# A change to a kernel

A Trainium2 kernel in raw Bass. Each change is traced through the code before it is run; then its result is given, and at the end why.

## The inputs

From the reference program:

~~~python
D_MODEL = 1024
BATCH = 1
SEQ = 256
DEPTH = 1
CHUNK = 64
N_MEM = 256
EPS = 1e-6
SB_HEADS = 8
SB_HEAD_DIM = 64
SB_WIDTH = SB_HEADS * SB_HEAD_DIM
SB_Q_BLOCK = 128
GDN_HEADS = 4
GDN_HEAD_DIM = 128
GDN_WIDTH = GDN_HEADS * GDN_HEAD_DIM
CONV_WIDTH = 4
X_HEADS = 4
X_HEAD_DIM = D_MODEL // X_HEADS
PEER_HEADS = 8
PEER_KEYS = 128
PEER_EXPERTS = PEER_KEYS * PEER_KEYS
PEER_TOPK = 16
PEER_QDIM = 256
PEER_TOKEN_BLOCK = 128
IN_SPLIT_SIZES = (SB_WIDTH, SB_WIDTH, SB_WIDTH, GDN_WIDTH, GDN_WIDTH, GDN_WIDTH, GDN_WIDTH,
                  GDN_HEADS, GDN_HEADS, D_MODEL, D_MODEL)
IN_COLS = 3 * SB_WIDTH + 4 * GDN_WIDTH + 2 * GDN_HEADS + 2 * D_MODEL
GLA_HEADS = 4
GLA_DK = 128
GLA_DV = 128
GLA_LOWRANK = 16
GLA_TAU = 16.0
GLA_QK = GLA_HEADS * GLA_DK
GLA_V = GLA_HEADS * GLA_DV
SGU_GROUPS = 4
SGU_GROUP_DIM = 128
SGU_BLOCK = 128
SGU_W = SGU_GROUPS * SGU_GROUP_DIM
PEER_DKEY = 256
PEER_NKEYS = 128
PEER_EXPERTS_2 = PEER_NKEYS * PEER_NKEYS
def setup_inputs(seed=0):
    out = dict(first_inputs(seed))
    for name, value in second_inputs(seed + 1).items():
        if name != "x":
            out[name + "_2"] = value
    return out
def setup_inputs(seed=0):
    import zlib
    import numpy as np
    out = dict(_drawn_inputs(seed))
    spreads = {}
    factors = {'g_cross': 3.327,
     'g_mem': 2.79,
     'gla_norm_g_2': 67.424,
     'sgu_ln_g_2': 154.462,
     'sgu_ln_b_2': 156.218,
     'sgu_b_2': 74.261,
     'g_peer': 3.065,
     'norm2_g_2': 21.175}
    for name, (base, spread) in spreads.items():
        noise = np.random.default_rng([zlib.crc32(name.encode()), seed]).standard_normal(out[name].shape)
        drawn = base * np.exp(spread * noise) if base else spread * noise
        out[name] = __import__('jax').numpy.asarray(drawn.astype(out[name].dtype))
    for name, factor in factors.items():
        out[name] = (out[name] * factor).astype(out[name].dtype)
    return out
~~~

## The kernel

This version passes the check below. Parts that the changes do not touch are left out, as marked.

~~~python
import itertools
from contextlib import ExitStack
import concourse.bass as bass
from concourse import mybir
ALU = mybir.AluOpType
ACT = mybir.ActivationFunctionType
AX = mybir.AxisListType
F32 = mybir.dt.float32
F32R = mybir.dt.float32r
I32 = mybir.dt.int32
U32 = mybir.dt.uint32
P = 128
S = 256
NT = S // P
D = 1024
KD = D // P
BANK = 512
BANKS = 8
CH = 64
# ... lines 20 to 22 left out
SB_HEADS, SB_DIM = 8, 64
SB_W = SB_HEADS * SB_DIM
GH, GD = 4, 128
GW = GH * GD
# ... lines 27 to 29 left out
PH, TOPK, NK = 8, 16, 128
LOWRANK = 16
GLA_TAU = 16.0
RAW, SPLIT, PARTS = 4, 2, 2
# ... lines 34 to 53 left out
        self.sem, self.base, self.n = sem, 0, 0
    def up(self, by=1):
        self.n += by
        return by
    def at(self, k):
        return self.base + k
class Core:
    def __init__(self, nc, ctx):
        self.nc, self.ctx, self.signals, self.names = nc, ctx, {}, {}
        self.units, self.loaded, self.load_limit, self.query_slot, self.repeated = [], 0, 0, 0, set()
        self.used_at, self.high_parts, self.low_parts, self.reloads = {}, 0, 0, 0
        self.gains, self.gains_loaded, self.gains_used = [], 0, 0
        self.ps = ctx.enter_context(nc.psum_tensor("ps", [P, BANKS, BANK], F32))
# ... lines 67 to 70 left out
    def sb(self, name, shape, dt=F32, ctx=None, side=None):
        n = self.names[name] = self.names.get(name, 0) + 1
        name = name if n == 1 else f"{name}_{n}"
        return (ctx or self.ctx).enter_context(self.nc.sbuf_tensor(name, shape, dt, side=side))
# ... lines 75 to 81 left out
        self.XNT = tuple(self.sb(n, [P, KD, S], F32R, layer) for n in ("XNT_high", "XNT_low"))
# ... lines 83 to 161 left out
    def low(self, v, upto):
        while self.low_parts < upto:
            m, b = divmod(self.low_parts, PARTS)
            v.wait_ge(self.named("weights_high").sem, self.low_parts + 1)
            self.nc.vector.tensor_tensor(self.part(self.w_lo, m, b), self.raw_part(m, b), self.part(self.w_hi, m, b).bitcast(F32),
                                         ALU.subtract).then_inc(self.named("weights_low").sem, 1)
            self.low_parts += 1
# ... lines 169 to 173 left out
        self.K, self.src, self.units, self.dsts = K, src, units, dsts
# ... lines 175 to 179 left out
    def matmuls(self, pe, chunks):
        K = self.K
        ps, mm = K.ps, K.nc.tensor.matmul
        done = K.named("projected")
        for _n in range(min(chunks, CHUNKS * len(self.units) - self.chunk)):
            u, part = divmod(self.chunk, CHUNKS)
            m, (c, quarter) = self.units[u], divmod(part, CHUNKS // 2)
            hi, lo = K.split_weights(m)
            if part == 0 and u >= 2:
                pe.wait_ge(self.out.sem, self.out_base + u - 1)
            if c == 0 and quarter % 2 == 0:
                pe.wait_ge(K.named("weights_low").sem, PARTS * m + quarter // 2 + 1)
            for i in (2 * quarter, 2 * quarter + 1):
                for p, (w, x) in enumerate(((hi, self.src[0]), (hi, self.src[1]), (lo, self.src[0]))):
                    last = mm(ps[:, 6 + u % 2, c * S:(c + 1) * S], w[:, i, c * P:(c + 1) * P], x[:, i, :],
                              start=i == 0 and p == 0, stop=i == KD - 1 and p == 2)
            if part == CHUNKS - 1:
                last.then_inc(done.sem, done.up())
            self.chunk += 1
# ... lines 199 to 206 left out
        self.K, self.src, self.units, self.dst = K, src, units, dst
# ... lines 208 to 211 left out
    def matmuls(self, pe, chunks):
        K = self.K
        for _n in range(min(chunks, KD * len(self.units) - self.chunk)):
            u, i = divmod(self.chunk, KD)
            m = self.units[u][0]
            hi, lo = K.split_weights(m)
            if i == 0 and u >= 2:
                pe.wait_ge(self.out.sem, self.out.at(u - 1))
            if i % (KD // PARTS) == 0:
                pe.wait_ge(K.named("weights_low").sem, PARTS * m + i // (KD // PARTS) + 1)
            for p, (w, x) in enumerate(((hi, self.src[0]), (hi, self.src[1]), (lo, self.src[0]))):
                last = K.nc.tensor.matmul(K.ps[:, 6 + u % 2, 0:UNIT_COLS], x[:, i, P:2 * P], w[:, i, :],
                                          start=i == 0 and p == 0, stop=i == KD - 1 and p == 2)
            if i == KD - 1:
                last.then_inc(self.done.sem, self.done.up())
            self.chunk += 1
    def add(self, v):
        u = self.added
        c = self.units[u][1]
        v.wait_ge(self.done.sem, self.base + u + 1)
        self.K.nc.vector.tensor_tensor(self.dst[:, 1, c:c + UNIT_COLS], self.K.ps[:, 6 + u % 2, 0:UNIT_COLS], self.dst[:, 1, c:c + UNIT_COLS],
                                       ALU.add).then_inc(self.out.sem, self.out.up())
        self.added += 1
class Setup:
    def __init__(self, K, A):
        self.K, self.A = K, A
# ... lines 238 to 246 left out
        self.K.nc.gpsimd.affine_select(out=ap, in_=ap, compare_op=op, fill=fillv, base=base, pattern=pattern,
                                       channel_multiplier=channel).then_inc(self.chk.sem, self.chk.up())
    def first(self):
        K, A, nc = self.K, self.A, self.K.nc
        with nc.Block() as block:
            @block.sync
            def _(sp):
                x_in = K.named("x_in")
                sp.dma_start(K.X[:, :, :], A["x"].rearrange("(t p) d -> p t d", p=P)).then_inc(x_in.sem, x_in.up(16))
# ... lines 256 to 266 left out
    def loads(self, sp):
        K, A = self.K, self.A
# ... lines 269 to 283 left out
        K, nc, ps = self.K, self.K.nc, self.K.ps
# ... lines 285 to 290 left out
        K, nc, ps = self.K, self.K.nc, self.K.ps
# ... lines 292 to 296 left out
        K, sig = self.K, self.K.named("gate_exp")
# ... lines 298 to 300 left out
        K, chk, fill, keep, g = self.K, self.chk, self.fill, self.keep, self.K.nc.gpsimd
# ... lines 302 to 338 left out
def cols_jobs(K, units, src, dst, op, engine, arg=None, scale=1.0):
    out, c = [], 0
    for n in units:
        cols = K.units[n][2]
        for off in range(0, cols, UNIT_COLS):
            k = min(2, (cols - off) // P)
            d, a = dst, arg
            if len(dst.shape) == 3:
                d = dst[:, c:c + k, :]
                a = arg[:, c:c + k, :] if arg is not None else None
            out.append(("T", n, src, off, P, k, d, op, engine, a, scale))
            c += k
    return out
NORM_JOBS = [("N", None, None, 0, 0, 0, None, None, "V", None, 1.0)] * 2 * NT
def rows_jobs(K, units, src, dst, op, engine, scale=1.0, tiles=NT):
    out, c = [], 0
    for n in units:
        cols = K.units[n][2]
        out.append(("R", n, src, 0, cols, tiles, dst[:, 0:tiles, c:c + cols], op, engine, None, scale))
        c += cols
    return out
def stage_project(K, jobs, splits=(), split_waits={}, conv=None, norm_next=False, sigmoid=None, queries=None,
                  norm=None, extra=None, setup=None, ahead=0):
    nc = K.nc
    ps = K.ps
    done, e_act, e_vec, step, wlo, s_hi, s_lo, padded, taps, silu, gate = (K.named(n) for n in (
        "projected", "evacuated_act", "evacuated_vec", "evacuation_step", "weights_low",
        "operand_high", "operand_low", "conv_padded", "conv_taps", "conv_silu", "gate_sigmoid"))
# ... lines 367 to 371 left out
        both = n_at is not None and n_at[0] == n_at[1]
# ... lines 373 to 393 left out
        K.used_at[jobs[j][1]] = done.n + j + 1 - ahead
    merged_at = min((j for j, _i in split_waits), default=0)
    prefetch = last_unit + 1 if queries else min(last_unit + 2, K.load_limit)
    with nc.Block() as block:
# ... lines 398 to 423 left out
        def _(pe):
            for j, (kind, n, src, off, m, k, dst, op, e, arg, scale) in enumerate(jobs):
# ... lines 426 to 431 left out
                if kind == "N":
# ... lines 433 to 435 left out
                    for i in range(4):
                        last = nc.tensor.transpose(ps[:, bank_of(j), i * P:(i + 1) * P],
                                                   n_rows[:, T, (half * 4 + i) * P:(half * 4 + i + 1) * P], K.ident[:, :])
# ... lines 439 to 466 left out
        def _(act):
# ... lines 468 to 477 left out
            if sigmoid is not None:
                nc.scalar.activation(sigmoid, sigmoid, ACT.Sigmoid).then_inc(gate.sem, gate.up())
            for j, (kind, n, src, off, m, k, dst, op, e, arg, scale) in enumerate(jobs):
                if norm and n_at and j == n_at[0]:
                    if norm_arrived:
                        act.wait_ge(norm_arrived.sem, 16)
                    for T in range(1 if both else NT):
                        nc.scalar.activation(K.XN[:, T, :], n_src[:, T, :], ACT.Square, scale=float(D) ** -0.5,
# ... lines 486 to 502 left out
                if e == "A":
                    act.wait_ge(done.sem, done.at(j + 1 - ahead))
                    nc.scalar.activation(dst, bank(j), op, scale=scale).then_inc(e_act.sem, e_act.up())
# ... lines 506 to 516 left out
        def _(v):
# ... lines 518 to 525 left out
            def convolve(c0):
                raw, cv = conv[0], conv[1]
# ... lines 528 to 530 left out
                for j in range(TAPS):
                    for c in range(c0, c0 + 2):
                        tap = K.pcol[:, j * 3 * GH + c:j * 3 * GH + c + 1]
                        if j == 0:
                            nc.vector.tensor_scalar(cv[:, c, :], raw[:, c, j:j + S], tap, None,
                                                    ALU.mult).then_inc(taps.sem, taps.up())
                        else:
                            v.wait_ge(taps.sem, taps.n - 1)
                            nc.vector.scalar_tensor_tensor(out=cv[:, c, :], in0=raw[:, c, j:j + S], scalar=tap,
                                                           in1=cv[:, c, :], op0=ALU.mult,
                                                           op1=ALU.add).then_inc(taps.sem, taps.up())
            if not setup:
                K.low(v, PARTS * jobs[units_of[0]][1] + (PARTS if units_of[0] == 0 or ahead else 1))
            for j, (kind, n, src, off, m, k, dst, op, e, arg, scale) in enumerate(jobs):
# ... lines 545 to 569 left out
                if j in first:
                    K.low(v, min(PARTS * (n + 2), PARTS * prefetch))
                if e == "V":
                    v.wait_ge(done.sem, done.at(j + 1 - ahead))
                    if op == "scale":
                        nc.vector.tensor_scalar(dst, bank(j), scale, None, ALU.mult).then_inc(e_vec.sem, e_vec.up())
# ... lines 576 to 579 left out
                    else:
                        if sigmoid is not None:
                            v.wait_ge(gate.sem, gate.at(1))
# ... lines 583 to 593 left out
def stage_stick_breaking(K, qT, kT, v_rows, o_pair, fill):
    nc = K.nc
    ps = K.ps
    G = 4
    NG = SB_HEADS // G
    A, R = G * S, G * (S + P)
# ... lines 600 to 602 left out
    with ExitStack() as ctx, nc.Block() as block:
# ... lines 604 to 673 left out
        def _(act):
# ... lines 675 to 680 left out
            for g in range(NG):
                act.wait_ge(abs_out.sem, abs_out.at(2 * (g + 1)))
                ac.activation(lg[:, g, :], lg[:, g, :], ACT.Exp, scale=-1.0).then_inc(a_step.sem, a_step.up())
# ... lines 684 to 695 left out
            for g in range(NG):
                act.wait_ge(o_ps.sem, o_ps.at(g + 1))
                ac.activation(o_pair[0][:, 2 * g:2 * g + 2, :], ps[:, 2 * g:2 * g + 2, 0:S], ACT.Copy).then_inc(o_out.sem, o_out.up())
        @block.vector
        def _(v):
            ve = nc.vector
            for g in range(NG):
                if g == 0:
                    K.low(v, PARTS * (fill.units[1] + 1))
# ... lines 705 to 707 left out
            K.low(v, PARTS * (fill.units[2] + 1))
            K.low(v, PARTS * (fill.units[3] + 1))
            for g in range(NG):
                v.wait_ge(o_out.sem, o_out.at(g + 1))
                ve.tensor_tensor(o_pair[1][:, 2 * g:2 * g + 2, :], ps[:, 2 * g:2 * g + 2, 0:S],
                                 o_pair[0][:, 2 * g:2 * g + 2, :].bitcast(F32), ALU.subtract).then_inc(o_low.sem, o_low.up())
        @block.gpsimd
        def _(pool):
# ... lines 716 to 722 left out
            for g in range(NG):
                mask(sp_, g, sp_done.sem, sp_done.at(2 * (g + 1)), sp_masked)
# ... lines 725 to 731 stand in the diff
    NB = NT * GH
    with ExitStack() as ctx, nc.Block() as block:
        def sb(name, shape, dt=F32):
            return K.sb("gd_" + name, shape, dt, ctx)
        def pairs(t):
            return t[:, :, :, :].rearrange("p t h c -> p (t h) c")
# ... lines 738 to 742 left out
        last = fill.units[-1]
# ... lines 744 to 747 left out
        e_lo, e_up, m_lo, m_up = (sb(n, [P, NT, GH, CH]) for n in ("e_lo", "e_up", "m_lo", "m_up"))
# ... lines 749 to 755 left out
        q_, k_, v_ = (cv[:, GH * n:GH * (n + 1), :] for n in range(3))
        egq, oT = k_, v_
        rows_ps, rows_out, squares, norm_ps, norm_inv, k_n, q_n = (sg(n) for n in (
            "rows_psum", "rows_out", "gd_squares", "gd_norm_psum", "inv_std", "normed", "gd_q_normalised"))
        dt_added, gate_exp, softplus, g_step, g_ready, beta_step, beta_rdy, gb_ready = (sg(n) for n in (
            "decay_logits", "gate_exp", "softplus", "gd_g_step", "gd_g", "gd_beta_step", "gd_beta", "gd_g_spread"))
        cum_ps, gc_ps, gc_all, cum_out, col_exp, diff_rdy, expo, dec, gc_exp = (sg(n) for n in (
            "gd_cum_psum", "gd_cum_chunk_psum", "gd_cum_all_psum", "gd_cum", "cum_exp", "gd_difference", "gd_exponents", "decays", "gd_cum_all_exp"))
        gram_k, gram_q, masks, low_beta, A_rdy, qk_rdy, kt_ps, kt_out = (sg(n) for n in (
            "gd_gram_k", "gd_gram_q", "gd_masked_gram", "gd_low_beta", "gd_A", "gd_qk", "keys_psum", "keys_out"))
        q_lev, x_first, z_ps, z_out, xT_ps, x_ps, xT_out, x_out = (sg(n) for n in (
            "gd_level_A", "gd_first_x_psum", "gd_z_psum", "gd_z", "gd_xT_psum", "gd_x_psum", "gd_xT", "gd_x"))
        rhs, be_rdy, sol_ps, w_ps, sol_out, w_out, qdec = (sg(n) for n in (
            "gd_rhs", "gd_beta_decayed", "gd_solved_psum", "gd_w_psum", "gd_solved", "gd_w", "gd_q_decayed"))
        ws_ps, v_new, kv_ps, scaled_rdy, state, o_ps, o_out = (sg(n) for n in (
# ... lines 771 to 777 stand in the diff
            return c.rearrange("p t h -> p (t h)")
        def bm(mask, n=NB):
            return mask.unsqueeze(1).to_broadcast([P, n, CH])
# ... lines 781 to 787 left out
        def _(sp):
# ... lines 789 to 791 left out
            sp.dma_start(K.X[:, :, :], x_rows).then_inc(x_in.sem, x_in.up(16))
            K.reload(sp, last + 1)
            sp.wait_ge(x_in.sem, x_in.at(16))
        @block.gpsimd
        def _(pool):
# ... lines 797 to 800 left out
            g.tensor_tensor(pairs(m_lo), bm(K.low64[:, :]), bc(small2(beta), CH), ALU.mult).then_inc(low_beta.sem, low_beta.up())
            pool.wait_ge(A_rdy.sem, A_rdy.at(1))
            for n in range(1, len(LEVELS)):
                g.tensor_tensor(Q_[:, n, :, :, :].rearrange("p t h c -> p (t h) c"), pairs(e_lo), bm(K.level64[:, n, :]),
                                ALU.mult).then_inc(q_lev.sem, q_lev.up())
            pool.wait_ge(kt_out.sem, kt_out.at(NT))
            pool.wait_ge(col_exp.sem, col_exp.at(3))
            for T in range(NT):
                g.tensor_tensor(kd[:, T, :, :], kr[:, T, :, :], bc(ekd[:, T, :], P), ALU.mult).then_inc(rhs.sem, rhs.up())
# ... lines 810 to 815 stand in the diff
            ve.tensor_scalar(eb, eb, 1.0, None, ALU.add).then_inc(beta_step.sem, beta_step.up())
            v.wait_ge(softplus.sem, softplus.at(1))
            ve.scalar_tensor_tensor(out=soft, in0=dtx, scalar=0.0, in1=lnx, op0=ALU.max,
# ... lines 819 to 824 left out
            K.low(v, PARTS * (fill.units[4] + 1))
# ... lines 826 to 831 left out
            ve.tensor_tensor(pairs(e_up), bank8(0), bc(small2(gcol), CH), ALU.subtract).then_inc(diff_rdy.sem, diff_rdy.up())
            v.wait_ge(diff_rdy.sem, diff_rdy.at(1))
            ve.scalar_tensor_tensor(out=pairs(e_lo), in0=pairs(e_up), scalar=-1.0, in1=bm(K.low64[:, :]),
                                    op0=ALU.mult, op1=ALU.mult).then_inc(expo.sem, expo.up())
            v.wait_ge(expo.sem, expo.at(1))
            ve.tensor_tensor(pairs(e_up), pairs(e_up), bm(K.up64[:, :]), ALU.mult).then_inc(expo.sem, expo.up())
# ... lines 838 to 843 left out
            ve.tensor_tensor(pairs(m_lo), pairs(m_lo), bank8(2), ALU.mult).then_inc(masks.sem, masks.up())
            v.wait_ge(masks.sem, masks.at(1))
            v.wait_ge(dec.sem, dec.at(1))
            ve.tensor_tensor(pairs(e_lo), pairs(e_lo), pairs(m_lo), ALU.mult).then_inc(A_rdy.sem, A_rdy.up())
# ... lines 848 to 850 left out
            v.wait_ge(gram_q.sem, gram_q.at(1))
            ve.tensor_tensor(pairs(m_up), bank8(3), bm(K.up64[:, :]), ALU.mult).then_inc(masks.sem, masks.up())
            for T in range(NT):
# ... lines 854 to 865 stand in the diff
            for n in range(1, len(LEVELS)):
                for T in range(NT):
                    at = NT * (n - 1) + T + 1
# ... lines 869 to 877 left out
                    ve.tensor_tensor(vb[:, T, :, :], vr[:, T, :, :], bc(beta[:, T, :], P), ALU.mult).then_inc(rhs.sem, rhs.up())
                    ve.tensor_tensor(kbe[:, T, :, :], kr[:, T, :, :], bc(beta_e[:, T, :], P), ALU.mult).then_inc(rhs.sem, rhs.up())
                elif n <= 2 * NT:
# ... lines 881 to 886 stand in the diff
                    v.wait_ge(ws_ps.sem, ws_ps.at(n))
                    v.wait_ge(sol_out.sem, sol_out.at(T + 1))
# ... lines 889 to 894 left out
                    v.wait_ge(scaled_rdy.sem, scaled_rdy.at(n))
                    v.wait_ge(kv_ps.sem, kv_ps.at(n + 1))
# ... lines 897 to 907 stand in the diff
            K.low(v, PARTS * (fill.units[7] + 1))
            for T in range(NT):
                o, tt = oT[:, :, T * P:(T + 1) * P], slice(T * P, (T + 1) * P)
                v.wait_ge(o_sq.sem, o_sq.at(T + 1))
                ve.scalar_tensor_tensor(out=o, in0=o, scalar=K.gdn_gain, in1=gzT[:, :, tt],
# ... lines 913 to 917 left out
                ve.tensor_tensor(o_pair[1][:, :, tt], o, o_pair[0][:, :, tt].bitcast(F32),
                                 ALU.subtract).then_inc(o_low.sem, o_low.up())
            K.low(v, PARTS * (last + 1) + 1)
        @block.scalar
# ... lines 922 to 927 stand in the diff
            act.wait_ge(gate_exp.sem, gate_exp.at(2))
            ac.activation(expx, absx, ACT.Exp, scale=-1.0).then_inc(gate_exp.sem, gate_exp.up())
            act.wait_ge(gate_exp.sem, gate_exp.at(3))
            ac.activation(lnx, expx, ACT.Ln, bias=1.0).then_inc(softplus.sem, softplus.up())
# ... lines 932 to 940 left out
            ac.activation(sq, sq, ACT.Exp, scale=-0.5).then_inc(norm_inv.sem, norm_inv.up())
            act.wait_ge(expo.sem, expo.at(1))
            ac.activation(e_lo[:, :, :, :], e_lo[:, :, :, :], ACT.Exp).then_inc(dec.sem, dec.up())
            act.wait_ge(expo.sem, expo.at(2))
            ac.activation(e_up[:, :, :, :], e_up[:, :, :, :], ACT.Exp).then_inc(dec.sem, dec.up())
# ... lines 946 to 977 left out
            for n in range(NCH):
# ... lines 979 to 984 left out
                if n == 1:
                    ac.activation(gate, gate, ACT.Sigmoid).then_inc(gated.sem, gated.up())
                    fill.evacuate(act)
                    K.high(act, PARTS * (fill.units[7] + 1))
                if n == 2 or n == NCH - 1:
                    t = n // 2 - (n == 2)
                    act.wait_ge(on_ps.sem, on_ps.at(t + 1))
                    ac.activation(osq[:, t, :, :], bank4(1 + 3 * t), ACT.Ln, scale=1.0 / GD,
                                  bias=K.eps[:, 0:1]).then_inc(on_ln.sem, on_ln.up())
                    act.wait_ge(on_ln.sem, on_ln.at(t + 1))
                    ac.activation(osq[:, t, :, :], osq[:, t, :, :], ACT.Exp, scale=-0.5).then_inc(on_inv.sem, on_inv.up())
            for T in range(NT):
                tt = slice(T * P, (T + 1) * P)
                act.wait_ge(o_gated.sem, o_gated.at(T + 1))
                ac.activation(o_pair[0][:, :, tt], oT[:, :, tt], ACT.Copy).then_inc(o_high.sem, o_high.up())
            fill.evacuate(act)
            K.high(act, PARTS * (last + 2))
            fill.evacuate(act)
        @block.tensor
# ... lines 1004 to 1009 stand in the diff
                last.then_inc(rows_ps.sem, rows_ps.up())
            fill.matmuls(pe, 2)
# ... lines 1012 to 1044 left out
            for T in range(NT):
                for h in range(GH):
                    last = tr(ps[:, 4 + T, h * P:(h + 1) * P], k_[:, h, T * P:(T + 1) * P], K.ident[:, :])
# ... lines 1048 to 1057 left out
            for T in range(NT):
                pe.wait_ge(x_first.sem, x_first.at(T + 1))
                pe.wait_ge(kt_out.sem, kt_out.at(T + 1) if T else kt_out.at(1))
                if T == 0:
                    pe.wait_ge(masks.sem, masks.at(1))
# ... lines 1063 to 1069 left out
            pe.wait_ge(masks.sem, masks.at(2))
# ... lines 1071 to 1117 left out
            for n in range(NCH):
# ... lines 1119 to 1136 left out
                if n == 0:
                    pe.wait_ge(qk_rdy.sem, qk_rdy.at(1))
# ... lines 1139 to 1144 stand in the diff
                    o = ps[:, 3 * (n % 2), h * CH:(h + 1) * CH]
                    if n:
                        mm(o, states[:, (n - 1) % 2, h, :], q_[:, h, n * CH:(n + 1) * CH], start=True, stop=False)
                    last = mm(o, u_[half(b), T, h, :], e_up[half(b), T, h, :], start=n == 0, stop=True)
# ... lines 1149 to 1159 left out
def stage_cross_attention(K, qT, kT, v_rows, o_pair, fill):
    nc = K.nc
    ps = K.ps
    sg = K.named
    sc = float(XD) ** -0.5
    f = fill.units
    s_ps, mx, nmx, ex, den, w_rdy, wt_ps, wt_out, o_ps, o_out, o_low = (sg(n) for n in (
        "att_scores", "x_max", "x_neg_max", "softmax_exp", "softmax_inverse_sum", "att_weights", "transposed_psum", "transposed_vec",
        "heads_out_psum", "heads_out", "operand_low"))
    with ExitStack() as ctx, nc.Block() as block:
# ... lines 1170 to 1177 left out
        def _(pe):
# ... lines 1179 to 1188 left out
            def weights(h):
# ... lines 1190 to 1192 left out
                for m in range(NM // P):
                    for T in range(NT):
                        at = (m * NT + T) * P
                        last = nc.tensor.transpose(ps[:, 2 + h % 2, at:at + P], pr[:, h, T, m * P:(m + 1) * P], K.ident[:, :])
# ... lines 1197 to 1217 left out
        def _(v):
# ... lines 1219 to 1233 left out
            def low(h):
                v.wait_ge(o_out.sem, o_out.at(h + 1))
                ve.tensor_tensor(o_pair[1][:, 2 * h:2 * h + 2, :], ps[:, 4 + h % 2, :].rearrange("p (c s) -> p c s", s=S),
                                 o_pair[0][:, 2 * h:2 * h + 2, :].bitcast(F32), ALU.subtract).then_inc(o_low.sem, o_low.up())
            K.low(v, PARTS * (f[2] + 1))
            maximum(0)
            K.low(v, PARTS * (f[3] + 1))
            normalise(0)
            maximum(1)
            K.low(v, PARTS * (f[3] + 2))
# ... lines 1244 to 1251 left out
            low(0)
            transposed(3)
            low(1)
            low(2)
            low(3)
        @block.scalar
        def _(act):
            def exponent(h):
                act.wait_ge(nmx.sem, nmx.at(h + 1))
                for T in range(NT):
                    nc.scalar.activation(pr[:, h, T, :], ps[:, h % 2, T * NM:(T + 1) * NM], ACT.Exp, bias=m_[:, h, T:T + 1], scale=sc,
# ... lines 1263 to 1275 left out
            for h in range(XH):
                act.wait_ge(o_ps.sem, o_ps.at(h + 1))
                nc.scalar.activation(o_pair[0][:, 2 * h:2 * h + 2, :], ps[:, 4 + h % 2, :].rearrange("p (c s) -> p c s", s=S),
                                     ACT.Copy).then_inc(o_out.sem, o_out.up())
    K.end_stage()
def stage_gla_sgu(K, qT, kr, vr, rT, alT, suT, sv, ya_pair, yb_pair, fill):
    nc = K.nc
    ps = K.ps
    sg = K.named
    (lo_ps, z_rdy, l_rdy, la_rdy, sfx, kdec, kdr, kv_ps, st, o_ps, o_out, osq, on_ps, on_sd, vs,
     mean, var, lsd, vn_r, mix, y_made, y_high) = (sg(n) for n in (
# ... lines 1287 to 1289 left out
    with ExitStack() as ctx, nc.Block() as block:
        def sb(name, shape, dt=F32):
            return K.sb("gl_" + name, shape, dt, ctx)
        zl, lg, ek = (sb(n, [P, NT, GW]) for n in ("z", "lg", "ek"))
        kd = lg
        dc = sb("dc", [P, NT, GH, 2])
        St = sb("S", [P, NCH, GH, P])
# ... lines 1297 to 1350 left out
        def _(v):
# ... lines 1352 to 1354 left out
            ve.tensor_tensor(zl[:, :, :], ps[:, 0:NT, :], K.bgate[:, :].unsqueeze(1).to_broadcast([P, NT, GW]),
# ... lines 1356 to 1358 left out
            ve.tensor_scalar(mu[:, :], mu[:, :], 1.0 / GW, None, ALU.mult).then_inc(vs.sem, vs.up())
            v.wait_ge(vs.sem, vs.n)
            ve.tensor_tensor(sv[:, :, :], sv[:, :, :], mu[:, :].unsqueeze(2).to_broadcast([P, NT, GW]),
                             ALU.subtract).then_inc(mean.sem, mean.up())
            K.low(v, PARTS * (f[1] + 1))
# ... lines 1364 to 1367 left out
            K.low(v, PARTS * (f[2] + 1))
            v.wait_ge(kdec.sem, kdec.at(2))
            ve.tensor_tensor(kd[:, :, :], kr[:, :, :], ek[:, :, :], ALU.mult).then_inc(kdr.sem, kdr.up())
            K.low(v, PARTS * (f[3] + 1))
# ... lines 1372 to 1390 left out
            ve.tensor_tensor(vn[:, :, :], vn[:, :, :], K.ln_b[:, :].unsqueeze(1).to_broadcast([P, NT, GW]),
                             ALU.add).then_inc(vn_r.sem, vn_r.up())
            K.low(v, PARTS * (f[4] + 1))
# ... lines 1394 to 1404 left out
            K.low(v, PARTS * (f[5] + 1))
# ... lines 1406 to 1411 left out
            K.low(v, PARTS * (f[-1] + 1) + 1)
        @block.scalar
        def _(act):
# ... lines 1415 to 1419 left out
            ac.activation(lg[:, :, :], lg[:, :, :], ACT.Exp, scale=-1.0).then_inc(l_rdy.sem, l_rdy.up())
# ... lines 1421 to 1425 left out
            ac.activation(ek[:, :, :], ps[:, 2:4, :], ACT.Exp, scale=1.0 / GLA_TAU).then_inc(kdec.sem, kdec.up())
            ac.activation(dc[:, :, :, :], ps[:, 4, 0:16].rearrange("p (t h n) -> p t h n", t=NT, h=GH), ACT.Exp,
                          scale=1.0 / GLA_TAU).then_inc(kdec.sem, kdec.up())
# ... lines 1429 to 1434 left out
            ac.activation(sd[:, :], vv[:, :], ACT.Sqrt, scale=1.0 / GW, bias=K.eps[:, 0:1]).then_inc(lsd.sem, lsd.up())
# ... lines 1436 to 1444 left out
            ac.activation(sq[:, :, :], ps[:, 3:5, :].rearrange("p b (h s) -> p (b h) s", s=S), ACT.Ln,
                          scale=1.0 / GD, bias=K.eps[:, 0:1]).then_inc(on_sd.sem, on_sd.up())
            act.wait_ge(on_sd.sem, on_sd.at(1))
            ac.activation(sq[:, :, :], sq[:, :, :], ACT.Exp, scale=-0.5).then_inc(on_sd.sem, on_sd.up())
# ... lines 1449 to 1455 left out
def stage_peer(K, rows, sk, nkeys, sk_dma, table_u, table_v, gelu, after, second, queries, out=None, unit=None):
    nc = K.nc
    ps = K.ps
    sg = K.named
# ... lines 1460 to 1464 left out
    sq_act, std, inv, normed, t_ps, t_act, t_vec = (sg(n) for n in (
        "mean_square_act", "std", "inv_std", "normed", "transposed_psum", "transposed_act", "transposed_vec"))
    sk_ps, sk_out = sg("keys_psum"), sg("keys_out")
    q_out, s_ps, s_out = (sg("key_" + n) for n in ("query", "scores", "scores_out"))
    q_ps, wlo = sg("heads_out_psum"), sg("weights_low")
    u_used, pe_used, vec_used = sg("u_used"), sg("v_used_pe"), sg("v_used_vec")
    u_in = [sg(f"u_in{g}") for g in range(RING)]
    v_in = [sg(f"v_in{g}") for g in range(VRING)]
    tk, picked = sg("topk_step"), sg("experts_picked")
    g_exp, g_inv, act_r, wts, dia, out_r, ready, x_ps = (sg(n) for n in (
        "softmax_exp", "softmax_inverse_sum", "ex_activated", "ex_weights", "diagonals", "ex_added", "ex_table_ready", "ex_tokens_in_psum"))
    with ExitStack() as ctx, nc.Block() as block:
        def sb(name, shape, dt=F32):
            return K.sb("ex_" + name, shape, dt, ctx)
# ... lines 1479 to 1497 left out
        stored = sg("stored")
        diag = sb("diag", [P, DIAGS, P])
        gate, gsum, ginv = sb("gate", [P, 2, TOPK]), sb("gsum", [P, 2]), sb("ginv", [P, 2])
        hidden, active, weight = (sb(n, [P, 2, TOPK]) for n in ("hidden", "active", "weight"))
        c1 = cand[:, :, :].rearrange("p a b -> p (a b)")
        c2 = cand2[:, :, :].rearrange("p a b -> p (a b)")
# ... lines 1504 to 1518 left out
        def scaled(v, T, k):
# ... lines 1520 to 1524 left out
            v.wait_ge(sg(f"gain_in{n % GAIN_SLOTS}").sem, 16 * (n // GAIN_SLOTS + 1))
# ... lines 1526 to 1602 left out
        def _(v):
            ve = nc.vector
            def top_k(g, part):
# ... lines 1606 to 1633 left out
                elif part == 3:
# ... lines 1635 to 1639 left out
                    ve.match_replace(c2, bv[:, 0:8], c1, NEG).then_inc(tk.sem, 1)
                elif part == 4:
                    after(15)
                    ve.max(bv[:, 8:16], c2).then_inc(tk.sem, 1)
                    after(16)
                    ve.max_index(bp[:, 8:16], bv[:, 8:16], c2).then_inc(tk.sem, 1)
# ... lines 1646 to 1712 left out
            def normalise(T):
                v.wait_ge(std.sem, std.at(T + 1))
                ve.reciprocal(iv[:, T:T + 1], sd[:, T:T + 1]).then_inc(inv.sem, inv.up())
                if T == 0:
                    v.wait_ge(sg(f"gain_in{gain_slot}").sem, 16 * gain_load)
# ... lines 1718 to 1724 left out
            def weigh(g):
# ... lines 1726 to 1731 left out
                ve.scalar_tensor_tensor(out=weight[:, g % 2, :], in0=active[:, g % 2, :], scalar=ginv[:, g % 2:g % 2 + 1],
                                        in1=gate[:, g % 2, :], op0=ALU.mult, op1=ALU.mult).then_inc(wts.sem, 1)
# ... lines 1734 to 1737 left out
            def first_low(half):
                v.wait_ge(t_act.sem, t_act.at(NT + half + 1))
                hi, lo = (x[:, half * 4:half * 4 + 4, 0:P] for x in K.XNT)
# ... lines 1741 to 1743 left out
            K.low(v, PARTS * (second.units[2][0] + 1))
# ... lines 1745 to 1747 left out
            K.low(v, PARTS * (second.units[3][0] + 1))
# ... lines 1749 to 1797 left out
            for k in range(after):
                scaled(v, NT - 1, k)
                if unit and k == 0:
                    K.low(v, PARTS * unit + 1)
        @block.scalar
        def _(act):
# ... lines 1804 to 1817 left out
            def gate_exp(g):
                act.wait_ge(tk.sem, tk.at(TK_EARLY + TK_STEPS * g + TK_SHIFTED))
                nc.scalar.activation(gate[:, g % 2, :], shifted[:, g % SHIFTS, :], ACT.Exp,
# ... lines 1821 to 1824 left out
            def first_square(T):
                if T:
                    act.wait_ge(second.out.sem, second.out.at(len(second.units)))
                nc.scalar.activation(K.XN[:, T, :], K.X[:, T, :], ACT.Square, scale=float(D) ** -0.5,
# ... lines 1829 to 1862 left out
            for g in range(HEADS):
# ... lines 1864 to 1866 left out
                for s in range(TOPK):
# ... lines 1868 to 1879 left out
                    nc.scalar.activation(diag[:, n % DIAGS, :], K.ident[:, :], ACT.Copy,
                                         scale=weight[:, g % 2, s:s + 1]).then_inc(dia.sem, 1)
# ... lines 1882 to 1886 left out
            if unit:
                act.wait_ge(pe_used.sem, pe_used.at(on_tensor(more_tensor) + 1))
                act.wait_ge(vec_used.sem, vec_used.at(before_on_vector(more_vector) + 1))
                for half in range(2):
                    act.wait_ge(second.done.sem, second.base + len(second.units) + half + 1)
                    nc.scalar.activation(K.XNT[0][:, half * 4:half * 4 + 4, 0:P],
# ... lines 1893 to 1942 left out
        def _(pe):
# ... lines 1944 to 1971 left out
            def keys(b):
# ... lines 1973 to 1978 left out
                for n in range(4 * b, min(4 * b + 4, nkeys)):
                    last = nc.tensor.transpose(ps[:, key_bank(b), (n % 4) * P:(n % 4 + 1) * P], sk[:, n, :], K.ident[:, :])
                last.then_inc(sk_ps.sem, sk_ps.up())
            def columns(T):
# ... lines 1983 to 1985 left out
                for half in range(2):
                    for k in range(4):
                        last = nc.tensor.transpose(ps[:, 2 * NT + 2 * T + half, k * P:(k + 1) * P],
                                                   K.XN[:, T, (half * 4 + k) * P:(half * 4 + k + 1) * P], K.ident[:, :])
                    last.then_inc(t_ps.sem, t_ps.up())
            def first_columns():
                pe.wait_ge(normed.sem, normed.at(NT + after))
                for half in range(2):
                    for k in range(4):
                        last = nc.tensor.transpose(ps[:, 2 * NT + half, k * P:(k + 1) * P],
                                                   K.X[:, 0, (half * 4 + k) * P:(half * 4 + k + 1) * P], K.ident[:, :])
                    last.then_inc(second.done.sem, second.done.up())
            def first_product():
# ... lines 1999 to 2001 left out
                for i in range(KD // PARTS):
                    for p, (w, x) in enumerate(((hi, K.XNT[0]), (hi, K.XNT[1]), (lo, K.XNT[0]))):
# ... lines 2004 to 2054 left out
    K.gains_used = first_gain + 1 + after
    K.end_stage()
def program(nc, A, out):
    with ExitStack() as root:
        K = Core(nc, root)
        sb = K.sb
        K.X = sb("X", [P, NT, D])
        K.XN = sb("XN", [P, NT, D])
        K.wring = sb("wring", [P, RAW, UNIT])
        K.gain = sb("gain", [P, GAIN_SLOTS, D])
        K.ident, K.ones, K.neg_ones, K.neg_tri, K.upper, K.lower, K.same = (
            sb(name, [P, P]) for name in ("ident", "ones", "neg_ones", "neg_tri", "upper", "lower", "same"))
        K.in_chunk = sb("in_chunk", [P, 2, P])
        K.id64, K.up64, K.low64 = (sb(name, [P, CH]) for name in ("id64", "up64", "low64"))
        K.level64 = sb("level64", [P, len(LEVELS), CH])
        K.eps, K.unread = sb("eps", [P, 1]), sb("unread", [P, 1])
        K.iota16i, K.iota16 = sb("iota16i", [P, TOPK], I32), sb("iota16", [P, TOPK])
        K.NPROW = TAPS * 3 * GH + 1 + GH
        K.prow, K.pcol = sb("prow", [64, P]), sb("pcol", [P, 64])
        K.gdn_gain = K.pcol[:, TAPS * 3 * GH:TAPS * 3 * GH + 1]
        K.gla_gain = K.pcol[:, TAPS * 3 * GH + 1:K.NPROW]
        K.wgu = sb("wgu", [LOWRANK, GW])
        K.a_log, K.a_exp, K.dt_bias = sb("a_log", [P, GH]), sb("a_exp", [P, GH]), sb("dt_bias", [P, GH])
        K.sgu_wT = sb("sgu_wT", [P, GH, P])
        K.gains = [A[n] for n in ("g_mix", "g_mem", "g_cross", "g_peer", "g_final", "norm1_g", "norm2_g", "final_g")]
        W1, W2 = A["w_in"], A["w_in_2"]
# ... lines 2081 to 2087 stand in the diff
        u_ckv, u_cq, u_co = add(A["w_ckv"], 0, 2 * D), add(A["w_cq"], 0, D), add(A["w_co"], 0, D)
        u_co += K.repeat_units(u_co[0:2])
        u_k2, u_q2, u_v2, u_r2 = (add(W2, n * GW, GW) for n in (1, 0, 2, 3))
        u_al, u_su, u_sv = add(W2, 4 * GW, P, P), add(W2, 4 * GW + LOWRANK, GW), add(W2, 5 * GW + LOWRANK, GW)
        u_gate2 = add(W2, gates2, GW) + add(W2, gates2 + D, D) + add(W2, gates2 + GW, GW)
# ... lines 2093 to 2095 left out
        K.load_limit = u_k2[0]
# ... lines 2097 to 2101 left out
        def second_tile(units):
            return SecondTile(K, K.XNT, [(units[n], UNIT_COLS * (n % RAW)) for n in (2, 3, 4, 5)], K.X)
        def merge(ups, out_units, pa, pb, gA, gB, queries=None, norm=None, extra=None):
            with ExitStack() as c:
                pm = K.XNT if queries else split_pair("merged", KD, c)
                jobs = cols_jobs(K, ups[0], pa, gA, "mul", "V")
                jobs += cols_jobs(K, ups[1], pb, gA, "mul_add", "V", arg=gB)
                n, pairs = len(jobs), KD // 2
                out = rows_jobs(K, out_units[0:RAW], pm, K.X, "add", "V", tiles=1 if queries else NT)
# ... lines 2111 to 2114 left out
                splits = [(gA[:, 2 * j:2 * j + 2, :], pm[0][:, 2 * j:2 * j + 2, :], pm[1][:, 2 * j:2 * j + 2, :], pairs + j + 1)
                          for j in range(pairs)]
                stage_project(K, jobs, splits, {(n, 2 * j): j + 1 for j in range(pairs)}, norm_next=queries is not None,
                              sigmoid=gB, queries=queries, norm=norm, extra=extra)
        with ExitStack() as c:
            gates = sb("gates", [P, 2 * KD, S], ctx=c)
            gA, gB = gates[:, 0:KD, :], gates[:, KD:2 * KD, :]
# ... lines 2122 to 2128 stand in the diff
                    sv_ = sb("sb_v", [P, 4, S], ctx=c3)
                    sv_r = sv_[:, :, :].rearrange("p a b -> p (a b)").rearrange("p (t n) -> p t n", t=NT)
                    with ExitStack() as c4:
                        raw = sb("raw", [P, 3 * GH, S + TAPS - 1], ctx=c4)
                        K.sgu_raw, K.level = sb("sgu_raw", [P, GH, P], ctx=c4), sb("level", [P, len(LEVELS), P], ctx=c4)
                        jobs = cols_jobs(K, u_conv, K.XNT, raw[:, :, TAPS - 1:], "scale", "V")
                        parts = [2 * NT + j for j in (1, 3, 5, 7, 9, 11)]
                        jobs += cols_jobs(K, u_sb[0:2], K.XNT, sq_, ACT.Copy, "A", scale=float(SB_DIM) ** -0.5)
# ... lines 2137 to 2143 stand in the diff
                    stage_stick_breaking(K, sq_, sk_, sv_r, o_sb, fill)
                stage_delta_rule(K, cv, gz, ba, o_g, fill, gA, A["x"].rearrange("(t p) d -> p t d", p=P))
            sk_dma, mem_in, rows_dma = K.named("keys_in"), K.named("mem_in"), K.named("second_rows_in")
# ... lines 2147 to 2157 left out
        with ExitStack() as c:
            c.enter_context(keys)
            c.enter_context(rows2)
            with ExitStack() as c2:
                qT, kT = sb("xa_q", [P, KD, S], ctx=c2), sb("xa_k", [P, KD, S], ctx=c2)
                vr = mem
                jobs = cols_jobs(K, u_ckv[0:4], memT, kT, ACT.Copy, "A")
                jobs += rows_jobs(K, u_ckv[4:8], memT, vr, "scale", "V")
                jobs[3:3] = NORM_JOBS
                stage_project(K, jobs, norm=(K.X, K.XN, K.XNT, (0, 0), None, None))
                mem_pair.close()
                pair = K.XNT
                fill = Filler(K, K.XNT, u_cq, [qT[:, 2 * h:2 * h + 2, :] for h in range(XH)])
# ... lines 2171 to 2173 left out
                stage_project(K, rows_jobs(K, u_co[0:RAW], pair, K.X, "add", "V", tiles=1), norm_next=True,
# ... lines 2175 to 2182 left out
            with ExitStack() as c2:
                K.bgate, K.ln_g, K.ln_b, K.sgu_bias = (sb(n, [P, GW], ctx=c2) for n in ("bgate", "ln_g", "ln_b", "sgu_bias"))
# ... lines 2185 to 2188 left out
                gates = sb("gates2", [P, 2 * KD, S], ctx=c2)
                gA, gB = gates[:, 0:KD, :], gates[:, KD:2 * KD, :]
                ya, yb = split_pair("ya", GH, c2), split_pair("yb", GH, c2)
                with ExitStack() as c3:
                    q2, r2, su = (sb("g2_" + n, [P, GH, S], ctx=c3) for n in ("q", "r", "su"))
                    k2, v2, sv = (sb("g2_" + n, [P, NT, GW], ctx=c3) for n in ("k", "v", "sv"))
                    al = sb("g2_al", [LOWRANK, S], ctx=c3)
                    second_half = tuple(x[:, :, P:2 * P] for x in K.XNT)
                    jobs = rows_jobs(K, u_k2[0:1], K.XNT, k2, "scale", "V", tiles=1)
                    jobs += rows_jobs(K, u_k2[0:1], second_half, k2[:, 1:2, :], "scale", "V", tiles=1)
                    jobs += rows_jobs(K, u_k2[1:2], K.XNT, k2[:, :, UNIT_COLS:2 * UNIT_COLS], "scale", "V")
                    jobs += cols_jobs(K, u_q2, K.XNT, q2, "scale", "V", scale=float(GD) ** -0.5)
                    jobs += rows_jobs(K, u_v2, K.XNT, v2, "scale", "V")
                    jobs += cols_jobs(K, u_r2, K.XNT, r2, ACT.Silu, "A")
                    jobs += cols_jobs(K, u_al, K.XNT, al[:, :], "scale", "V")
                    jobs += cols_jobs(K, u_su, K.XNT, su, ACT.Gelu_apprx_tanh, "A")
                    jobs += rows_jobs(K, u_sv, K.XNT, sv, ACT.Gelu_apprx_tanh, "A")
                    jobs += cols_jobs(K, u_gate2[0:2], K.XNT, gA[:, 0:4, :], ACT.Sigmoid, "A")
                    stage_project(K, NORM_JOBS + jobs, norm=(K.X, K.XN, K.XNT, None, 2 * NT + 1, None), extra=second_rows, ahead=2)
                    fill = Filler(K, K.XNT, u_gate2[2:8], [gates[:, c:c + 2, :] for c in (8, 10, 12, 14, 4, 6)])
# ... lines 2209 to 2215 left out
_SHAPES = {
    "x": (S, D), "mem": (NM, D), "g_mix": (D,), "w_in": (D, 3 * SB_W + 4 * GW + 2 * GH + 2 * D),
    "gdn_conv": (TAPS, 3 * GW), "gdn_a_log": (GH,), "gdn_dt_bias": (GH,), "gdn_norm_g": (GD,),
    "w_sb_up": (SB_W, D), "w_gdn_up": (GW, D), "w_mix_out": (D, D), "g_cross": (D,), "g_mem": (D,),
    "w_cq": (D, D), "w_ckv": (D, 2 * D), "w_co": (D, D), "g_peer": (D,), "w_pq": (D, 2 * D),
    "peer_subkeys": (2 * PH, NK, P), "peer_u": (NK * NK, D), "peer_v": (NK * NK, D), "g_final": (D,),
    "norm1_g_2": (D,), "w_in_2": (D, 6 * GW + LOWRANK + 2 * D), "w_gate_up_2": (LOWRANK, GW), "b_gate_2": (GW,),
    "gla_norm_g_2": (GW,), "sgu_ln_g_2": (GW,), "sgu_ln_b_2": (GW,), "sgu_w_2": (GH, P, P), "sgu_b_2": (GH, P),
    "w_branch_a_2": (GW, D), "w_branch_b_2": (GW, D), "w_out_2": (D, D), "norm2_g_2": (D,),
# ... lines 2225 to 2242 left out
~~~

## The check

Each version is built for the chip and then run in the instruction-level simulator with its race detector on. The run must end, and the outputs must be finite and agree with the reference within bounds. A version can fail by a data race, a semaphore race, a deadlock, NaN or inf, wrong values, a read of memory that it has not written, or a refusal by the build. The simulator fills memory that was never written with NaN and refuses most reads of bytes that still belong to an earlier tile.

## Change 1, to the kernel above

~~~diff
--- before.py
+++ after.py
@@ -725,7 +725,7 @@
             for g in range(NG):
                 mask(aw, g, v_exp.sem, v_exp.at(2 * (g + 1)), masked)
     K.end_stage()
-def stage_delta_rule(K, cv, gzT, ba, o_pair, fill, gate, x_rows):
+def stage_delta_rule(K, cv, gzT, baT, o_pair, fill, gate, x_rows):
     nc = K.nc
     ps = K.ps
     sg = K.named
@@ -771,7 +771,8 @@
             "gd_ws_psum", "gd_v_new", "kv_psum", "gd_state_scaled", "state", "heads_out_psum", "heads_out"))
         o_sq, on_ps, on_ln, on_inv, o_gain, o_gated, o_high, o_low = (sg(n) for n in (
             "heads_squares", "heads_norm_psum", "gd_o_norm_ln", "heads_norm_inverse", "gd_o_gain", "gated_out", "operand_high", "operand_low"))
-        gated, x_in = sg("gate_sigmoid"), sg("x_in")
+        gated, x_in, ba_ps = sg("gate_sigmoid"), sg("x_in"), sg("gd_gates_psum")
+        ba = ps[:, 1, 64:64 + 2 * GH * NT].rearrange("p (t c) -> p t c", t=NT)
         def bc(col, w):
             return col.unsqueeze(len(col.shape)).to_broadcast(list(col.shape) + [w])
         def small2(c):
@@ -810,6 +811,7 @@
         @block.vector
         def _(v):
             ve = nc.vector
+            v.wait_ge(ba_ps.sem, ba_ps.at(1))
             ve.tensor_tensor(dtx, ba[:, :, GH:2 * GH], K.dt_bias[:, :].unsqueeze(1).to_broadcast([P, NT, GH]),
                              ALU.add).then_inc(dt_added.sem, dt_added.up())
             v.wait_ge(gate_exp.sem, gate_exp.at(3))
@@ -854,12 +856,8 @@
                 v.wait_ge(xT_ps.sem, xT_ps.at(T + 1))
                 ve.tensor_tensor(XT[:, T, :, :], bm(K.id64[:, :], GH), half4(3 * T + 2), ALU.subtract).then_inc(xT_out.sem, xT_out.up())
                 ve.tensor_tensor(X_[:, T, :, :], bm(K.id64[:, :], GH), Q_[:, 0, T, :, :], ALU.subtract).then_inc(x_out.sem, x_out.up())
-            v.wait_ge(dec.sem, dec.at(2))
-            v.wait_ge(masks.sem, masks.at(2))
-            ve.tensor_tensor(pairs(e_up), pairs(e_up), pairs(m_up), ALU.mult).then_inc(qk_rdy.sem, qk_rdy.up())
             v.wait_ge(col_exp.sem, col_exp.at(1))
             ve.tensor_tensor(beta_e, beta, egc, ALU.mult).then_inc(be_rdy.sem, be_rdy.up())
-            K.low(v, PARTS * (fill.units[5] + 1))
             v.wait_ge(kt_out.sem, kt_out.at(NT))
             v.wait_ge(be_rdy.sem, be_rdy.at(1))
             v.wait_ge(gc_exp.sem, gc_exp.at(NT))
@@ -881,6 +879,10 @@
                     T = n - 1 - NT
                     ve.tensor_tensor(q_[:, :, T * P:(T + 1) * P], q_[:, :, T * P:(T + 1) * P], egq[:, :, T * P:(T + 1) * P],
                                      ALU.mult).then_inc(qdec.sem, qdec.up())
+                    K.low(v, PARTS * fill.units[5] + T + 1)
+            v.wait_ge(dec.sem, dec.at(2))
+            v.wait_ge(masks.sem, masks.at(2))
+            ve.tensor_tensor(pairs(e_up), pairs(e_up), pairs(m_up), ALU.mult).then_inc(qk_rdy.sem, qk_rdy.up())
             for n in range(NCH - 1):
                 T, b = divmod(n, 2)
                 if n:
@@ -897,11 +899,11 @@
                     if n >= 2:
                         v.wait_ge(o_ps.sem, o_ps.at(n))
                     ve.tensor_tensor(states[:, n % 2, :, :], scaled[:, :, :], bank4(5), ALU.add).then_inc(state.sem, state.up())
+                    K.low(v, PARTS * fill.units[6] + n)
                 else:
                     v.wait_ge(kv_ps.sem, kv_ps.at(1))
                     v.wait_ge(rhs.sem, rhs.at(6))
                     ve.tensor_copy(states[:, 0, :, :], bank4(5)).then_inc(state.sem, state.up())
-                    K.low(v, PARTS * (fill.units[6] + 1))
             v.wait_ge(ws_ps.sem, ws_ps.at(NCH - 1))
             ve.tensor_tensor(u_[half(1), NT - 1, :, :], u_[half(1), NT - 1, :, :], bank4(2)[half(1)],
                              ALU.subtract).then_inc(v_new.sem, v_new.up())
@@ -922,6 +924,7 @@
         def _(act):
             ac = nc.scalar
             ac.activation(sq, cv[:, 0:2 * GH, :], ACT.Square).then_inc(squares.sem, squares.up())
+            act.wait_ge(ba_ps.sem, ba_ps.at(1))
             ac.activation(eb, ba[:, :, 0:GH], ACT.Exp, scale=-1.0).then_inc(gate_exp.sem, gate_exp.up())
             act.wait_ge(dt_added.sem, dt_added.at(1))
             ac.activation(absx, dtx, ACT.Abs).then_inc(gate_exp.sem, gate_exp.up())
@@ -1004,6 +1007,9 @@
         def _(pe):
             mm = nc.tensor.matmul
             tr = nc.tensor.transpose
+            for T in range(NT):
+                last = tr(ba[:, T, :], baT[:, T * P:(T + 1) * P], K.ident[0:2 * GH, 0:2 * GH])
+            last.then_inc(ba_ps.sem, ba_ps.up())
             for T in range(NT):
                 for h in range(GH):
                     last = tr(ps[:, 4 + T, h * P:(h + 1) * P], v_[:, h, T * P:(T + 1) * P], K.ident[:, :])
@@ -1139,6 +1145,8 @@
                     pe.wait_ge(sol_out.sem, sol_out.at(NT))
                 if n == 1:
                     pe.wait_ge(qdec.sem, qdec.at(NT))
+                if n:
+                    fill.matmuls(pe, 1)
                 if n >= 2:
                     pe.wait_ge(o_out.sem, o_out.at(n - 1))
                 for h in range(GH):
@@ -2081,7 +2089,7 @@
         gates1 = 3 * SB_W + 4 * GW + 2 * GH
         gates2 = 4 * GW + LOWRANK + 2 * GW
         add = K.add_units
-        u_conv, u_sb, u_gz, u_ba = add(W1, 3 * SB_W, 3 * GW), add(W1, 0, 3 * SB_W), add(W1, 3 * SB_W + 3 * GW, GW), add(W1, 3 * SB_W + 4 * GW, 2 * GH)
+        u_conv, u_sb, u_gz, u_ba = add(W1, 3 * SB_W, 3 * GW), add(W1, 0, 3 * SB_W), add(W1, 3 * SB_W + 3 * GW, GW), add(W1, 3 * SB_W + 4 * GW, P, P)
         u_gate1 = add(W1, gates1, 2 * D)
         u_up1 = add(A["w_sb_up"], 0, D, BANK), add(A["w_gdn_up"], 0, D, BANK)
         u_mix = add(A["w_mix_out"], 0, D)
@@ -2122,7 +2130,7 @@
             o_sb, o_g = split_pair("o_sb", GH, c), split_pair("o_g", GH, c)
             with ExitStack() as c2:
                 gz = sb("gzT", [P, GH, S], ctx=c2)
-                ba = sb("ba", [P, NT, 2 * GH], ctx=c2)
+                ba = sb("baT", [2 * GH, S], ctx=c2)
                 cv = sb("cv", [P, 3 * GH, S], ctx=c2)
                 with ExitStack() as c3:
                     sq_, sk_ = (K.XN[:, T, :].rearrange("p (c s) -> p c s", s=S) for T in range(NT))
@@ -2137,7 +2145,7 @@
                         jobs += cols_jobs(K, u_sb[2:4], K.XNT, sk_, ACT.Copy, "A")
                         jobs += rows_jobs(K, u_sb[4:6], K.XNT, sv_r, ACT.Copy, "A")
                         jobs += cols_jobs(K, u_gz, K.XNT, gz, ACT.Silu, "A")
-                        jobs += rows_jobs(K, u_ba, K.XNT, ba, "scale", "V")
+                        jobs += cols_jobs(K, u_ba, K.XNT, ba[:, :], "scale", "V")
                         stage_project(K, NORM_JOBS + jobs, conv=(raw, cv, parts), setup=setup,
                                       norm=(K.X, K.XN, K.XNT, (0, 0), 2 * NT, K.named("x_in")))
                     fill = Filler(K, K.XNT, u_gate1, [gates[:, 2 * u:2 * u + 2, :] for u in range(KD)])
~~~

### Trace

1. The diff in order.
 - The argument `ba` becomes `baT`.
 - New signal `gd_gates_psum` and new view `ba = ps[:, 1, 64:80]` as [128, 2, 8].
 - Vector waits `ba_ps.at(1)` before `dtx`.
 - The `e_up *= m_up` product, its two waits and `qk_rdy` move after the level loop, and `K.low` for unit 5 leaves that place.
 - Unit 5 is lowered one part at a time at n = 3 and 4.
 - Unit 6 is lowered one part at a time at n = 1 and 2 of the state loop, in place of whole at n = 0.
 - Scalar waits `ba_ps.at(1)` before `eb`.
 - TensorE gains two transposes at the stage's head, and one filler chunk at n = 1, 2, 3.
 - `u_ba` is loaded 128 columns wide, the SBUF tile becomes [8, 256], and its job becomes a column job.

2. Is the weight load in bounds? It starts at 3*512 + 4*512 = 3584 and ends at 3712. `w_in` has 3584 + 8 + 2048 = 5640 columns. The extra 120 columns are gate weights, finite and unused. `add(W2, 4 * GW, P, P)` has the same form for the low-rank tile. In bounds.

3. Does the projection land in the right orientation? `cols_jobs` with 128 columns makes one job: off 0, k = min(2, 1) = 1, `d = dst`, because `len(dst.shape)` is 2. The product is weight columns on partitions by 256 tokens, and the destination takes 8 partitions. Columns 0..7 are the gate logits, the first GH for beta and the next GH for the decay, the same order as before. The body of `bank(j)` is left out; `al[:, :]`, with 16 partitions, goes through the same call and operation, so its row count is cut to the destination there. The job count stays one, so `done.at(j + 1)` keeps its numbers. The SBUF tile grows from 64 to 1024 bytes per partition; growth is small.

4. Who writes `ba` before the reads? `tr(ba[:, T, :], baT[:, T*P:(T+1)*P], K.ident[0:8, 0:8])`: input [8, 128], identity [8, 8], output [128, 8] fp32. T = 0 writes bank 1 columns 64..71 and T = 1 columns 72..79. Both inputs start at partition 0. The Trainium skill's TensorE page says matmuls complete in program order, so the increment on the second covers the first. `baT` was written in an earlier block. Each fp32 output uses a 4-byte slot, so the 2-byte transpose pairing does not apply.

5. Are the readers legal? `dtx` has one PSUM input (`ba`) and one SBUF input (`K.dt_bias`); VectorE may take one PSUM input. `eb` is a ScalarE read of PSUM into SBUF. GpSimd's printed lines use `beta`, not `ba`. Legal.

6. Can the two readers meet in bank 1? Vector reads columns 68..71 and 76..79 once `ba_ps` is 1. Scalar issues the Square of `cv[:, 0:8, :]` first, 2048 elements per partition, then waits on the same count and reads columns 64..67 and 72..75. No semaphore orders the two reads. The Trainium skill's PSUM page says reads of one bank and quadrant by two engines collide if they fall in the same cycle. The values conflict in no way; the hazard is temporal. By the ScalarE timing the Square lasts over 1.7 us from the stage's start, while the two small transposes and an 8-element Vector read need a fraction of that. The Vector read should be over first, though no wait enforces it. This stays open as a possible conflict.

7. Can TensorE overwrite columns 64..79 of bank 1 before both reads? The next printed transposes write banks 4 and 5, and filler chunks write 6 and 7. Lines 1012 to 1044 hold the norm and cumulative products and are left out. Cumulative decays need `g`, which follows both reads through `dt_added` and `gate_exp`. The norm products need only `squares` for data, and their bank and place cannot be read. In the printed tail `bank4(1 + 3 * t)` uses bank 1 only after the state loop has begun, long after `ba` is dead. No printed line shows an early overwrite.

8. Does moving `qk_rdy` break a reader? TensorE's only printed wait is `if n == 0: pe.wait_ge(qk_rdy...)` before `mm(o, u_, e_up)`. Vector's new place precedes its state loop. Its waits, `dec.at(2)` and `masks.at(2)`, are met by work issued before the level loop: Scalar's second exponential and Vector's own `m_up` product. `m_up` and `e_up` have no printed writer in the level loop. GpSimd's level products read `e_lo`. `beta_e` has its own `col_exp.at(1)` wait. Nothing printed loses a guard.

9. Are the lowered counts right? With m = unit 5, n = 3 gives T = 0, target 2m + 1; n = 4 gives T = 1, target 2m + 2, equal to the old total. Unit 6: the state loop runs n = 0, 1, 2; targets 2m + 1 at n = 1 and 2m + 2 at n = 2, again the old total. Unit 7 follows after the loop. `low_parts` only rises, so `weights_low` values remain one per part.

10. Can the later lowering lock with the new chunks? A chunk with c = 0 and an even quarter waits for a half of its unit. The chunk at n = 1 stands after the n = 0 output work. If it opens unit 6, it needs Vector's n = 1 state, which waits `kv_ps.at(2)`. Whether TensorE issues that product earlier in iteration n = 1 is in lines 1119 to 1136, left out. The output section uses `states[:, (n - 1) % 2]`, and `if n == 1: pe.wait_ge(qdec...)` stands after the recurrence work, which suits issuing the key-value product first. Scalar's evacuation at n = 1 follows the second output, and TensorE's output product at n = 2 waits for `o_out.at(1)`. The full chunk sum is left out; `min(chunks, ...)` bounds any excess, and no cycle appears in print.

11. Do the evacuations remain paired with banks? Each new unit waits `self.out.sem` for the unit two before it, inside `matmuls`, so extra chunks cannot overwrite bank 6 or 7 early.

12. Weighing. Orientation, counts, legality and the moved product all close. The riskiest access is the PSUM view in bank 1: its writes are closed by `last.then_inc(ba_ps.sem, ba_ps.up())` and the two waits. The unordered reads on two engines are a possible bank conflict, separated in time by the Square, and the hidden norm products and chunk sums leave some doubt. The expected result is a pass, with a bank conflict or race as the foremost alternative.

Verdict before the run: it passes the check (chance of passing: 64 in 100).

### Result

The version failed with a data race.

~~~text
PsumBankConflict: PSUM bank conflict (core 0): Activation READ(ps) and the earlier DVE READ(ps) both use PSUM bank 1, partitions 0-31, and nothing orders them: the earlier instruction is DVE instruction #108 and engine Activation is only synchronized with DVE instructions through #107.
Prior Instruction I-1675 : DVE TensorTensor wait:S[gd_gates_psum]>=1 out=[dt.float32@gd_small_set:[[128, 128], [1, 8]]] in=[dt.float32@ps_set+580:[[4096, 128], [8, 2], [1, 4]], dt.float32@dt_bias_set:[[4, 128], [0, 2], [1, 4]]] op=AluOpType.add  update:S[decay_logits]++1
Current Instruction I-1843 : ACT Activation wait:S[gd_gates_psum]>=1 out=[dt.float32@gd_small_set+88:[[128, 128], [1, 8]]] in=[dt.float32@ps_set+576:[[4096, 128], [8, 2], [1, 4]], 0, -1, 0] func=ActivationFunctionType.Exp  update:S[gate_exp]++1
~~~

## Trying a fix

Step 6 left this open: `PsumBankConflict` names its two reads, DVE #108 (`dtx`) and Activation I-1843 (`eb`), both released by `gd_gates_psum` >= 1. The repair is to order them by semaphore; `dt_added` already marks the first. Keeping `squares` behind `eb` guards bank 1 too.

~~~diff
--- before.py
+++ after.py
@@ -924,8 +924,8 @@
         def _(act):
             ac = nc.scalar
+            act.wait_ge(ba_ps.sem, ba_ps.at(1))
+            act.wait_ge(dt_added.sem, dt_added.at(1))
+            ac.activation(eb, ba[:, :, 0:GH], ACT.Exp, scale=-1.0).then_inc(gate_exp.sem, gate_exp.up())
             ac.activation(sq, cv[:, 0:2 * GH, :], ACT.Square).then_inc(squares.sem, squares.up())
-            act.wait_ge(ba_ps.sem, ba_ps.at(1))
-            ac.activation(eb, ba[:, :, 0:GH], ACT.Exp, scale=-1.0).then_inc(gate_exp.sem, gate_exp.up())
-            act.wait_ge(dt_added.sem, dt_added.at(1))
             ac.activation(absx, dtx, ACT.Abs).then_inc(gate_exp.sem, gate_exp.up())
             act.wait_ge(gate_exp.sem, gate_exp.at(2))
~~~

Scalar reads bank 1 only after `dtx` has completed, and any TensorE product that waits for `squares` now follows both reads. `dtx` needs only the head transposes, so the earlier wait closes no cycle, and every signal keeps its count. The remaining risk lies in left-out lines: a bank 1 write with another guard, or the new filler chunks meeting the later `K.low` calls. These weigh less than the closed fault. Chance of passing: 77 in 100.

The patched version passed the check.

The run confirms that waiting for `dt_added` before the Exp cures the conflict; the patched version was not run on a chip. Moving the Square behind the Exp is extra order against a TensorE write that only left-out lines could show, and no run tested it alone. It gives up the Square's overlap with the head transposes and the `dtx` add. Scalar's `ba_ps` wait is now redundant. The change stays whole.

## Why change 1 failed

The rule comes from the message and the Trainium skill's PSUM page: two engines must not access one bank and quadrant at once, reads against reads included, whatever the columns. Before the change `ba` was an SBUF tile, written in an earlier block, so its two readers shared no bank.

On a chip the hazard is real by that page: an overlap raises `PSUM_COLLISION` and readers mostly get wrong data. Whether these two short reads overlap is not run; the long Square ahead of the Exp makes overlap unlikely, but nothing enforces the gap.

The trace in hindsight. Step 6 found the exact pair, wrote "No semaphore orders the two reads" and left it open as a possible conflict. It went wrong in the weight it gave to "The Vector read should be over first": it let the duration of the Square count in favour of a pass, though it said itself that no wait enforces it. A likely time gap closes nothing for a check that looks for order. The printed Scalar lines showed it: `act.wait_ge(ba_ps.sem, ba_ps.at(1))`, then the Exp, and only then the wait on `dt_added`.

Step 12 rightly said that `last.then_inc(ba_ps.sem, ba_ps.up())` and the two waits close the writes; they never order reader against reader. It then called the reads "separated in time by the Square" and ranked that unclosed conflict below a pass, on which the verdict turned.

Step 7 leaves the bank of the norm products unread, and says so; that is a matter of left-out lines. No second fault showed. The patched version passes with the moved `qk_rdy` product and the added filler chunks in place.

To carry over. When a change moves an operand from SBUF into PSUM, list every access to that bank and quadrant and find an order by semaphores, direct or through other instructions, between each two that are on different engines; a shared wait on the writer, or a long instruction in front of one reader, does not order them.
